# A change to a kernel

A Trainium2 kernel in Tile for eight cores. Each change is traced through the code before it is run; then its result is given, and at the end why.

## The inputs

From the reference program:

~~~python
D_MODEL = 1024
BATCH = 1
SEQ = 256
DEPTH = 2
CHUNK = 64
D_MIX = D_MODEL
D_POOL = D_MIX // 2
POOL_WINDOWS = (2, 4, 8, 16)
N_POOL_GROUPS = len(POOL_WINDOWS)
POOL_GROUP = D_POOL // N_POOL_GROUPS
D_MLSTM = D_MIX - D_POOL
N_MLSTM_HEADS = 4
MLSTM_HEAD_DIM = D_MLSTM // N_MLSTM_HEADS
CONV_WIDTH = 4
D_IN = D_POOL + 4 * D_MLSTM + 2 * N_MLSTM_HEADS
D_FF_DENSE = ((8 * D_MODEL // 3 + 127) // 128) * 128
N_EXPERTS = 8
TOP_K = 2
D_FF_EXPERT = 7 * D_MODEL // 2
N_DENSE_LAYERS = (DEPTH + 1) // 2
N_MOE_LAYERS = DEPTH // 2
ALPHA = (2 * DEPTH) ** 0.25
BETA = (8 * DEPTH) ** -0.25
LN_EPS = 1e-5
kernel_name = "hybrid_pool_mlstm_moe_deepnorm"
~~~

The reference program's inputs, by name, type and shape, before any split over the cores:

~~~text
x: bfloat16 [1, 256, 1024]
w_in: bfloat16 [2, 1024, 2568]
b_gates: bfloat16 [2, 8]
conv_w: bfloat16 [2, 4, 1024]
conv_b: bfloat16 [2, 1024]
pool_w: bfloat16 [2, 4, 128, 128]
pool_scale: bfloat16 [2, 512]
mlstm_g: bfloat16 [2, 512]
w_out: bfloat16 [2, 1024, 1024]
ln1_g: bfloat16 [2, 1024]
ln1_b: bfloat16 [2, 1024]
ln2_g: bfloat16 [2, 1024]
ln2_b: bfloat16 [2, 1024]
wg_dense: bfloat16 [1, 1024, 2816]
wu_dense: bfloat16 [1, 1024, 2816]
wd_dense: bfloat16 [1, 2816, 1024]
w_router: bfloat16 [1, 1024, 8]
b_router: bfloat16 [1, 8]
wg_exp: bfloat16 [1, 8, 1024, 3584]
wu_exp: bfloat16 [1, 8, 1024, 3584]
wd_exp: bfloat16 [1, 8, 3584, 1024]
~~~

## The kernel

This version passes the check below. Parts that the changes do not touch are left out, as marked.

~~~python
from concourse import mybir
import concourse.bass as bass
AF = mybir.ActivationFunctionType
ALU = mybir.AluOpType
AX = mybir.AxisListType
bf = mybir.dt.bfloat16
f32 = mybir.dt.float32
i32 = mybir.dt.int32
M8 = ("core_a", "core_b", "hbm")
ALPHA = 4.0 ** 0.25
EPS = 1e-5
LNEXP = "natural_log_exp_and_others"
GROUPS = [list(range(8))]
PUMPS = (0, 2, 8, 1, 11, 0, 3)
def input_shard_spec():
    return {
        "w_out": (None, None, M8),
        "wg_dense": (None, None, M8),
        "wu_dense": (None, None, M8),
        "wd_dense": (None, M8, None),
        "wg_exp": (None, None, None, "hbm"),
        "wu_exp": (None, None, None, "hbm"),
        "wd_exp": (None, None, "hbm", None),
    }
def kernel(tc, ins, outs):
    nc = tc.nc
    out = outs[0]
    V, S, G, T, SP = nc.vector, nc.scalar, nc.gpsimd, nc.tensor, nc.sync
    pid = nc.partition_id()
    hh = pid // 2
    pp = pid % 2
    NOSYNC = mybir.DependencyInfo(mybir.DependencyClass.NoSync, mybir.DependencyReason.DATA)
    SYNC = mybir.DependencyInfo(mybir.DependencyClass.Sync, mybir.DependencyReason.DATA)
    import contextlib
    es = contextlib.ExitStack()
    with es:
        cp = es.enter_context(tc.sbuf_pool(name="const", bufs=1))
        wp = es.enter_context(tc.sbuf_pool(name="wts", bufs=1))
        ap_ = es.enter_context(tc.sbuf_pool(name="act", bufs=1))
        tp = es.enter_context(tc.sbuf_pool(name="tmp", bufs=1))
        def ctile(shape, dt, name):
            return cp.tile(shape, dt, name=name)
        def act4(shape, dt, name):
            return ap_.tile(shape, dt, name=name, tag="act4", bufs=5)
        def tmp(shape, dt, name, tag=None, bufs=1):
            return tp.tile(shape, dt, name=name, tag=tag or name, bufs=bufs)
        queue, later, gates, sizes = [], [], [], []
        def load(dst, src, kb=256):
            i = SP.dma_start(out=dst, in_=src)
            depth = 6 if len(queue) < 9 else (3 if kb <= 256 else 2)
            if len(queue) >= depth:
                tc.add_manual_dep(i.ins, queue[-depth].ins.name, SYNC, reason="throttle")
            for g in gates:
                tc.add_manual_dep(i.ins, g.ins.name, SYNC, reason="exchange first")
            gates.clear()
            queue.append(i)
            return i
        def pump(n, gate=None):
            for _ in range(min(n, len(later))):
                load(*later.pop(0)())
            if gate is not None:
                gates.append(gate)
        x = ins["x"]
        xtok = act4([128, 2, 1024], bf, "xtok")
        for b in range(2):
            load(xtok[:, b], x[0, b * 128:(b + 1) * 128, :])
        gw = ctile([128, 2, 8, 8], bf, "gw")
        def load_gw(l):
            load(gw[:, l], ins["w_in"][l].rearrange("(k p) f -> p k f", p=128)[:, :, 2560:2568])
        load_gw(0)
        E0 = wp.tile([128, 8, 512], bf, name="E0", tag="s0")
        E1 = wp.tile([128, 8, 512], bf, name="E1", tag="s1")
        E2 = wp.tile([128, 4, 8, 128], bf, name="E2", tag="e2")
        def win(l, col):
            return ins["w_in"][l].rearrange("(k p) f -> p k f", p=128)[:, :, bass.ds(hh * 128 + col, 128)]
        def load_win(l, E):
            load(E[:, :, 0:128], win(l, 512))
            load(E[:, :, 128:256], win(l, 1024))
            load(E[:, :, 256:384], win(l, 1536))
            load(E2[:, l], win(l, 0))
            load(E[:, :, 384:512], win(l, 2048))
        load_win(0, E0)
        def load_wout(l):
            load(E2[:, 2 + l], ins["w_out"][l].rearrange("(k p) f -> p k f", p=128))
        load_wout(0)
        parC = ctile([96, 128], bf, "parC")
        parL = ctile([64, 128], bf, "parL")
        bgraw = ctile([128, 16], bf, "bgraw")
        pw = ctile([128, 2, 128], bf, "pw")
        S.dma_start(out=parC[0:64], in_=ins["conv_w"][:, :, :].rearrange("l j (c p) -> (l j c) p", p=128))
        S.dma_start(out=parC[64:80], in_=ins["conv_b"][:, :].rearrange("l (c p) -> (l c) p", p=128))
        S.dma_start(out=parC[80:88], in_=ins["pool_scale"][:, :].rearrange("l (c p) -> (l c) p", p=128))
        S.dma_start(out=parC[88:96], in_=ins["mlstm_g"][:, :].rearrange("l (c p) -> (l c) p", p=128))
        S.dma_start(out=bgraw[:], in_=ins["b_gates"][:, :].flatten().partition_broadcast(128))
        es.enter_context(tc.manual_schedule(engines={mybir.EngineType.PE}))
        ps = es.enter_context(contextlib.ExitStack())
        pA = ps.enter_context(tc.psum_pool(name="psA", bufs=1))
        def bank(shape, dt, name):
            return pA.tile(shape, dt, name=name, tag="b", bufs=7)
        def warm(n, t=None):
            if n:
                t = t if t is not None else pA.tile([128, 512], f32, name="wm", tag="f", bufs=1)
                for _ in range(n):
                    T.matmul(t[:], zerob[:, 0:128], zerob[:], start=True, stop=True)
# ... lines 105 to 127 left out
        hgb = ctile([128, 8], f32, "hgb")
        cw = lambda l, j, qk: hsel[:, l * 8 + j * 2 + qk: l * 8 + j * 2 + qk + 1]
        pcol = lambda i, l, k: par[:, i * 16 + l * 8 + k: i * 16 + l * 8 + k + 1]
        def sel_gates(l):
            V.tensor_copy(gsel[:, l].rearrange("p k (t o) -> p k t o", o=1), gw[:, l].rearrange("p k (t c) -> p k t c", c=4)[:, :, :, bass.ds(hh, 1)])
        def make_diag(l):
            for qk in range(2):
                for j in range(4):
                    V.tensor_scalar(diag[:, l, qk, j], identb[:], cw(l, j, qk), None, ALU.mult)
        ET = mybir.EngineType
        with tc.manual_schedule(engines={ET.PE, ET.DVE, ET.Pool}):
# ... lines 139 to 144 left out
            for i, nm in enumerate(("ln1_g", "ln1_b", "ln2_g", "ln2_b")):
                G.dma_start(out=parL[i * 16:(i + 1) * 16], in_=ins[nm][:, :].rearrange("l (c p) -> (l c) p", p=128))
            for l in range(2):
                G.dma_start(out=pw[:, l], in_=ins["pool_w"][l, bass.ds(hh, 1)].rearrange("o c d -> (o c) d"))
# ... lines 149 to 186 left out
        V.tensor_tensor(out=band[:], in0=bt[:], in1=xd[:], op=ALU.subtract)
        def seq_mm(items):
            n = len(items)
            for i, (o, l, r, st) in enumerate(items):
                T.matmul(o, l, r, start=st, stop=i == n - 1, skip_group_check=True)
        stc = ctile([128, 2, 2, 33], bf, "stc")
        G.memset(stc[:], 0.0)
        def exchange(rs, rb, nm, cc, sems, dst, S4):
            rq = tmp([128, 256], bf, "rq" + nm, "rqb")
            S.activation(rq[:], rb[:], AF.Square)
# ... lines 197 to 204 left out
            cc.remote_dma_broadcast_einops(S4[:], s4[:], remote_sem=sems[1], repeat="R p t -> S p R t")
            cc.wait_inc(sems[0], 16, acquire=[dst[:]])
            cc.wait_inc(sems[1], 16, acquire=[S4[:]])
        def open_block(outs_, n):
            blk = contextlib.ExitStack()
            cc = blk.enter_context(tc.collective(replica_groups=GROUPS, shared_outs=[o[:] for o in outs_], sems=n))
            return blk, cc
# ... lines 212 to 237 left out
        def gbcols(i, l, nm):
            t = tmp([128, 8, 33], bf, "gb" + nm, "gb")
            V.memset(t[:], 0.0)
            for z in range(2):
                V.tensor_copy(t[:, :, 32 * z:32 * z + 1], par[:, (i + z) * 16 + l * 8:(i + z) * 16 + l * 8 + 8].rearrange("p (k o) -> p k o", o=1))
            return t
        def fold(W, n, gb, sc, col):
            pf = pA.tile([33, 512], f32, name="pf", tag="f", bufs=1)
            for k in range(8):
                T.matmul(pf[:, 0:n], gb[:, k], W[:, k], start=k == 0, stop=k == 7)
            V.tensor_copy(sc[:, col:col + n], pf[:, 0:n])
        def own_norm(rown, rstd, mr, i, l, nm):
            pmr = bank([128, 256], f32, "pmr" + nm)
            for b in range(2):
                T.matmul(pmr[:, b * 128:(b + 1) * 128], mr[:, b:b + 1].to_broadcast([128, 128]), ident[:], start=b == 0, stop=b == 1, skip_group_check=True)
            h = tmp([128, 256], f32, "hown" + nm, "hown", 1)
            V.tensor_tensor(out=h[:], in0=rown[:], in1=rstd[:], op=ALU.mult)
            V.tensor_tensor(out=h[:], in0=h[:], in1=pmr[:], op=ALU.subtract)
            V.tensor_scalar(h[:], h[:], hgb[:, i * 2 + l: i * 2 + l + 1], hgb[:, (i + 1) * 2 + l:(i + 1) * 2 + l + 1], ALU.mult, ALU.add)
            return h
        def mixer(l, XT, E, ln, fill, mid=None, gap=None, pumps=(0, 0)):
            U = E2[:, l]
# ... lines 260 to 383 left out
            V.tensor_tensor_scan(mrep[:], psR[:], zeros[:], 0.0, ALU.max, ALU.max)
            mown = mrep[:, bass.ds(pp * 128, 128)]
            nm = tmp([128, 2, 128], f32, "nm")
            V.tensor_tensor(out=nm[:], in0=maskp[:], in1=mown.unsqueeze(1).to_broadcast([128, 2, 128]), op=ALU.subtract)
# ... lines 388 to 391 left out
            mrow = tmp([1, 128], f32, "mrow")
            V.tensor_copy(mrow[:], mrep[0:1, bass.ds(pp * 128, 128)])
            T.matmul(psM[:], mrow[:], ones[0:1, 0:1], start=True, stop=True)
            em = tmp([128, 1], f32, "em")
            V.tensor_tensor(out=em[:], in0=psM[:], in1=bcol[:, bass.ds(pp, 1)], op=ALU.add)
            V.tensor_scalar(em[:], em[:], -40.0, None, ALU.max)
            S.activation(em[:], em[:], AF.Exp, scale=-2.0)
            kq = tmp([128, 384], bf, "kq")
            cb = lambda z: hsel[:, 16 + 2 * l + z:17 + 2 * l + z]
            V.scalar_tensor_tensor(kq[:, 0:256], psC[:, 1], cb(1), sg[:, 0:256], ALU.add, ALU.mult)
            V.scalar_tensor_tensor(kq[:, 256:384], psC[:, 0, own], cb(0), sg[:, 256:384], ALU.add, ALU.mult)
            psS = bank([128, 2, 128], f32, "psS")
            for i in range(2):
# ... lines 405 to 419 left out
            V.tensor_scalar(dsq[:], dsq[:], dsq[:, 0:1], em[:, 0:1], ALU.mult, ALU.max)
            V.tensor_scalar(dn[:], dsq[:], EPS, mv[:, 1:2], ALU.mult, ALU.add)
            V.tensor_scalar(dn[:], dn[:], 1e-37, None, ALU.max)
            S.activation(dn[:], dn[:], AF.Ln)
            S.activation(dn[:], dn[:], AF.Exp, scale=-0.5)
            hn = tmp([128, 128], f32, "hnm")
            V.scalar_tensor_tensor(hn[:], psN[:, 0:128], mv[:, 0:1], so[:], ALU.subtract, ALU.mult)
            yb = tmp([128, 128], bf, "yb")
            V.tensor_scalar(yb[:], hn[:], dn[:, 0:1], None, ALU.mult)
            blks.append(opener())
            psY = bank([128, 128], bf, "psY")
            T.transpose(psY[:], yb[:], identb[:])
            ysl = V.tensor_scalar(ys[:, 1], psY[:], hsel[:, 22 + l:23 + l], None, ALU.mult)
            pump(pumps[0], ysl)
# ... lines 434 to 437 left out
            pump(pumps[1])
            fv = fill() if ln is None else fill(rstd, mr_)
            pX = bank([128, 256], f32, "pX")
            n = 0
            for j in range(2):
                for h in range(4):
                    T.matmul(pX[:].rearrange("p (a t) -> p a t", a=2), E2[:, 2 + l, j * 4 + h], yg[:, 2 * h:2 * h + 2, j], start=n == 0, stop=n == 7)
                    n += 1
            return blk, cc, pX, ((rstd, mr_, fv) if ln is not None else fv)
        xown = tmp([128, 256], f32, "xown")
        xg = tmp([128, 256], f32, "xg")
        V.tensor_copy(xown[:].rearrange("p (o t) -> p o t", o=1), xT[:, bass.ds(pid, 1), :])
        WG = wp.tile([128, 8, 352], bf, name="WG", tag="s2")
        WU = wp.tile([128, 8, 352], bf, name="WU", tag="s3")
        WD = wp.tile([128, 3, 1024], bf, name="WD", tag="s4")
        for z in range(4):
            load(WG[:, 2 * z:2 * z + 2], ins["wg_dense"][0].rearrange("(k p) f -> p k f", p=128)[:, 2 * z:2 * z + 2])
        for z in range(4):
            load(WU[:, 2 * z:2 * z + 2], ins["wu_dense"][0].rearrange("(k p) f -> p k f", p=128)[:, 2 * z:2 * z + 2])
        for z in range(3):
            n = 128 if z < 2 else 96
            load(WD[0:n, z], ins["wd_dense"][0, z * 128:z * 128 + n, :])
        load_gw(1)
        wr = ctile([128, 8, 8], bf, "wr")
        brow = ctile([128, 8], bf, "brow")
        lnrep = ctile([128, 4, 256], bf, "lnrep")
        gwr = ctile([128, 2, 8, 8], f32, "gwr")
        gws = ctile([128, 2, 8], f32, "gws")
        nse = ctile([128, 8], f32, "nse")
        ce = ctile([128, 8], f32, "ce")
        gwo = ctile([128, 9], bf, "gwo")
        gwf = ctile([128, 8], f32, "gwf")
        gwl = ctile([128, 8], bf, "gwl")
        def later_win(l, E):
            for dst, col in ((E[:, :, 0:128], 512), (E[:, :, 128:256], 1024), (E[:, :, 256:384], 1536), (E2[:, l], 0), (E[:, :, 384:512], 2048)):
                later.append(lambda dst=dst, col=col: (dst, win(l, col)))
            later.append(lambda: (E2[:, 2 + l], ins["w_out"][l].rearrange("(k p) f -> p k f", p=128)))
        later_win(1, E1)
        GUW, DW, slot_of = {}, {}, {}
        slots = ["x%d" % i for i in range(10)] + ["s2", "s3", "s4", "s0", "s1", "e2"] + ["x%d" % i for i in range(5)]
        def slot(shape, name):
            if name not in slot_of:
                slot_of[name] = wp.tile(shape, bf, name=name, tag=slots[len(slot_of)])
            return slot_of[name]
        def load_gu(j, z):
            GUW[j] = slot([128, 2, 8, 256], "gu_%d" % j)
            x_, c = j // 7, j % 7
            src = ins[("wg_exp", "wu_exp")[z]][0, bass.ds(hh + 4 * x_, 1), :, c * 256:(c + 1) * 256]
            return GUW[j][:, z], src.rearrange("o (k p) f -> p (o k) f", p=128), 512
        def load_d(j):
            h = (j % 2) * 2
            DW[j] = slot([128, 4, 1024], "d_%d" % (j // 2))[:, h:h + 2]
            x_, c = j // 7, j % 7
            src = ins["wd_exp"][0, bass.ds(hh + 4 * x_, 1), c * 256:(c + 1) * 256, :]
            return DW[j], src.rearrange("o (f p) d -> p (o f) d", p=128), 512
        for j in range(14):
            later.append(lambda j=j: load_gu(j, 0))
            later.append(lambda j=j: load_gu(j, 1))
            later.append(lambda j=j: load_d(j))
        SP.dma_start(out=wr[:], in_=ins["w_router"][0].rearrange("(k p) e -> p k e", p=128))
        SP.dma_start(out=brow[:], in_=ins["b_router"][0, :].partition_broadcast(128))
        for i, nm in enumerate(("ln1_g", "ln1_b", "ln2_g", "ln2_b")):
            SP.dma_start(out=lnrep[:, i], in_=ins[nm][1].rearrange("(q f) -> q f", q=4).unsqueeze(1).to_broadcast([4, 32, 256]))
        scf = tmp([33, 704], bf, "scf", "sc")
        gbs = []
        def mid0():
            psL = bank([128, 64], bf, "psL")
            T.transpose(psL[:], parL[:], identb[0:64, 0:64])
            V.tensor_copy(par[:, 0:64], psL[:])
            gbs.append(gbcols(0, 0, "10"))
        def fill0():
            V.tensor_copy(hgb[:].rearrange("p (m o) -> p m o", o=1), par[:, 0:64].rearrange("p (m c) -> p m c", c=8)[:, :, bass.ds(pid, 1)])
            V.tensor_scalar(xg[:], xown[:], ALPHA, hgb[:, 0:1], ALU.mult, ALU.mult)
            fold(WU, 352, gbs[0], scf, 352)
        ygs, blks = {}, []
        ygs[0] = act4([128, 8, 2, 128], bf, "yg0")
        R0 = act4([128, 8, 256], bf, "R0")
        S40 = tmp([128, 8, 4], f32, "S40")
        opener = lambda: open_block([ygs[0], R0, S40], 3)
        blk, cc, pX0, _ = mixer(0, xT, E0, None, fill0, mid0, lambda: fold(WG, 352, gbs[0], scf, 0), pumps=PUMPS[0:2])
        r0 = tmp([128, 256], f32, "r0", "rown", 2)
        rs = tmp([128, 256], bf, "rs0", "rs")
        V.scalar_tensor_tensor(rs[:], pX0[:], hgb[:, 0:1], xg[:], ALU.mult, ALU.add)
        rb = tmp([128, 256], bf, "rb0", "rb")
        V.scalar_tensor_tensor(rb[:], xown[:], ALPHA, pX0[:], ALU.mult, ALU.add)
        V.scalar_tensor_tensor(r0[:], xown[:], ALPHA, pX0[:], ALU.mult, ALU.add)
        exchange(rs, rb, "0", cc, cc.sems[1:], R0, S40)
        blk.close()
        pump(PUMPS[2])
        def router_params():
            for z in range(2):
                V.tensor_tensor(out=gwr[:, z], in0=wr[:], in1=par[:, z * 16 + 8:z * 16 + 16].unsqueeze(2).to_broadcast([128, 8, 8]), op=ALU.mult)
                V.tensor_reduce(gws[:, z], gwr[:, z].rearrange("p k e -> p e k"), axis=AX.X, op=ALU.add)
            pse = bank([128, 2, 8], f32, "pse")
            T.matmul(pse[:].rearrange("p z e -> p (z e)"), ones[:], gws[:].rearrange("p z e -> p (z e)"), start=True, stop=True)
            V.tensor_scalar(nse[:], pse[:, 0], -1.0, None, ALU.mult)
            V.tensor_tensor(out=ce[:], in0=pse[:, 1], in1=brow[:], op=ALU.add)
            V.memset(gwo[:], 1.0)
            V.tensor_copy(gwf[:].rearrange("p (o e) -> p o e", o=1), gwr[:, 0, bass.ds(pid, 1), :])
            V.tensor_copy(gwo[:, 0:8], gwf[:])
            V.tensor_tensor(out=gwl[:], in0=gwf[:], in1=gwo[:, 0:8], op=ALU.subtract)
# ... lines 539 to 543 left out
        V.tensor_copy(iotab[:], iota[:])
        V.tensor_scalar(trisb[:], dif[:, 128:256], 0.0, None, ALU.is_gt)
        FT = [(0, 128), (128, 128), (256, 96)]
        pg = []
        for j, (f0, n) in enumerate(FT):
            p = bank([128, 2, 256], f32, "pg%d" % j)
            pg.append(p)
            for z, W in enumerate((WG, WU)):
                for k in range(8):
                    T.matmul(p[0:n, z], W[:, k, f0:f0 + n], R0[:, k], start=z == 0 and k == 0, stop=False, skip_group_check=True)
            if j == 1:
                rstd0, _, st0, mr0, lexp = stats(S40, 0, "0")
                pre = S.preload_act_table_set("silu_and_others")
                tc.add_manual_dep(pre.ins, lexp.ins.name, NOSYNC, reason="table")
# ... lines 558 to 560 left out
        at = tmp([128, 3, 256], bf, "at")
# ... lines 562 to 571 left out
        tc.add_manual_dep(pre.ins, lastsilu.ins.name, NOSYNC, reason="table")
# ... lines 573 to 580 left out
        for i in range(4):
            fsl = (V.tensor_copy if i % 2 == 0 else S.copy)(fs[:, 2 * i:2 * i + 2], pf[i][:])
        pump(0, fsl)
        pump(PUMPS[3])
        fr = act4([128, 8, 256], bf, "fr")
        R2 = act4([128, 8, 256], bf, "R2")
# ... lines 587 to 598 left out
        rs2 = tmp([128, 256], bf, "rs2", "rs")
        V.scalar_tensor_tensor(rs2[:], pa[:], hgb[:, 4:5], hg0[:], ALU.mult, ALU.add)
        rb2 = tmp([128, 256], bf, "rb2", "rb")
        V.scalar_tensor_tensor(rb2[:], h0[:], ALPHA, pa[:], ALU.mult, ALU.add)
        V.scalar_tensor_tensor(r2[:], h0[:], ALPHA, pa[:], ALU.mult, ALU.add)
        warm(2)
        exchange(rs2, rb2, "2", cc, cc.sems[1:], R2, S42)
        blk.close()
        pump(PUMPS[4])
        warm(4)
        def fill1(rs_, m_):
            h = own_norm(r2, rs_, m_, 2, 0, "2")
            warm(4)
            return h
        ygs[1] = act4([128, 8, 2, 128], bf, "yg1")
        RT = act4([128, 8, 148], f32, "RT")
        opener = lambda: open_block([ygs[1], RT], 2)
        blk, cc, pX1, (_, _, x1) = mixer(1, R2, E1, (S42, 1, "2", sci), fill1, pumps=PUMPS[5:7])
        selT = ctile([128, 2, 32], bf, "selT")
        selB = ctile([128, 2, 32], bf, "selB")
        s16 = ctile([128, 16], f32, "s16")
        V.memset(selT[:], 0.0)
        V.memset(selB[:], 0.0)
        V.tensor_reduce(s16[:], ident[:].rearrange("p (r q) -> p q r", q=16), axis=AX.X, op=ALU.add)
        for b in range(2):
            V.tensor_copy(selT[:, b, b * 16:(b + 1) * 16], ident[:, bass.ds(pid * 16, 16)])
            V.tensor_copy(selB[:, b, b * 16:(b + 1) * 16], s16[:])
        gm = ctile([128, 128], f32, "gm")
        V.tensor_reduce(gm[:, 0:32], ident[:].rearrange("p (r q) -> p q r", q=32), axis=AX.X, op=ALU.add)
        V.tensor_scalar(gm[:, 0:32], gm[:, 0:32], 1.0 / 1024, None, ALU.mult)
        for q in range(1, 4):
            V.tensor_copy(gm[:, q * 32:(q + 1) * 32], gm[:, 0:32])
        rb1 = tmp([128, 256], bf, "rb1", "rb")
        V.scalar_tensor_tensor(rb1[:], x1[:], ALPHA, pX1[:], ALU.mult, ALU.add)
        r1 = tmp([128, 256], f32, "r1", "rown", 2)
        V.scalar_tensor_tensor(r1[:], x1[:], ALPHA, pX1[:], ALU.mult, ALU.add)
        rl1 = tmp([128, 256], bf, "rl1", "rs")
        V.tensor_tensor(out=rl1[:], in0=r1[:], in1=rb1[:], op=ALU.subtract)
        r1q = tmp([128, 256], bf, "r1q", "rqb")
        S.activation(r1q[:], rb1[:], AF.Square)
        ptk = bank([128, 2, 128], bf, "ptk")
        for b in range(2):
            T.transpose(ptk[:, b], rb1[:, b * 128:(b + 1) * 128], identb[:])
        pl = bank([128, 2, 10], f32, "pl")
        for b in range(2):
            bs = slice(b * 128, (b + 1) * 128)
            T.matmul(pl[:, b, 0:9], rb1[:, bs], gwo[:], start=b == 0, stop=False, skip_group_check=True)
            T.matmul(pl[:, b, 0:8], rb1[:, bs], gwl[:], start=False, stop=False, skip_group_check=True)
            T.matmul(pl[:, b, 9:10], r1q[:, bs], onesb[:, 0:1], start=False, stop=False, skip_group_check=True)
            T.matmul(pl[:, b, 0:9], rl1[:, bs], gwo[:], start=False, stop=b == 1, skip_group_check=True)
        rt = tmp([128, 148], f32, "rt")
        S.copy(rt[:, 0:128].bitcast(bf), ptk[:].rearrange("p b d -> p (b d)"))
        rtl = V.tensor_copy(rt[:, 128:148], pl[:].rearrange("p b s -> p (b s)"))
        pump(0, rtl)
        cc.remote_dma_broadcast_einops(RT[:], rt[:], remote_sem=cc.sems[1], repeat="R p f -> S p R f")
        cc.wait_inc(cc.sems[1], 16, acquire=[RT[:]])
        blk.close()
        pump(len(later))
        ps.close()
        pB = es.enter_context(tc.psum_pool(name="psB", bufs=1, reuse_waits="tile"))
        gu = [pB.tile([128, 2, 256], f32, name="gu%d" % i) for i in range(4)]
        yq = [pB.tile([128, 512], f32, name="yq%d" % i) for i in range(4)]
        for t in gu + yq[2:]:
            T.matmul((t[:].rearrange("p a t -> p (a t)") if t in gu else t[:]), zerob[:, 0:128], zerob[:], start=True, stop=True)
        tot = tmp([128, 2, 10], f32, "tot")
        V.tensor_reduce(tot[:].rearrange("p b s -> p (b s)"), RT[:, :, 128:148].rearrange("p r s -> p s r"), axis=AX.X, op=ALU.add)
        mu = tmp([128, 2], f32, "mu")
        V.tensor_scalar(mu[:], tot[:, :, 8], 1.0 / 1024, None, ALU.mult)
        vr = tmp([128, 2], f32, "vr")
        V.tensor_tensor(out=vr[:], in0=mu[:], in1=mu[:], op=ALU.mult)
        V.scalar_tensor_tensor(vr[:], tot[:, :, 9], 1.0 / 1024, vr[:], ALU.mult, ALU.subtract)
        V.tensor_scalar(vr[:], vr[:], 0.0, None, ALU.max)
        S.activation(vr[:], vr[:], AF.Ln, bias=epsc[:, 0:1])
        rsd = tmp([128, 2], f32, "rsd")
        S.activation(rsd[:], vr[:], AF.Exp, scale=-0.5)
        hT_tok = act4([128, 2, 1024], bf, "hT_tok")
        nmr = tmp([128, 2], f32, "nmr")
        V.scalar_tensor_tensor(nmr[:], mu[:], -1.0, rsd[:], ALU.mult, ALU.mult)
        for b in range(2):
            S.activation(hT_tok[:, b].rearrange("p (r d) -> p r d", r=8), RT[:].bitcast(bf)[:, :, b * 128:(b + 1) * 128], AF.Identity, scale=rsd[:, b:b + 1], bias=nmr[:, b:b + 1])
        lg = tmp([128, 2, 8], f32, "lg")
        mx = tmp([128, 2, 8], f32, "mx")
        for b in range(2):
            V.scalar_tensor_tensor(lg[:, b], nse[:], mu[:, b:b + 1], tot[:, b, 0:8], ALU.mult, ALU.add)
            V.scalar_tensor_tensor(lg[:, b], lg[:, b], rsd[:, b:b + 1], ce[:], ALU.mult, ALU.add)
            V.max(mx[:, b], lg[:, b])
        lo = tmp([128, 2, 2], f32, "lo")
        V.tensor_copy(lo[:].rearrange("p b (x o) -> p b x o", o=1), lg[:].rearrange("p b (x c) -> p b x c", c=4)[:, :, :, bass.ds(hh, 1)])
        sel = tmp([128, 2, 2], f32, "sel")
        V.tensor_tensor(out=sel[:], in0=lo[:], in1=mx[:, :, 1:2].to_broadcast([128, 2, 2]), op=ALU.is_ge)
        selb = tmp([128, 2, 2], bf, "selb")
        V.tensor_copy(selb[:], sel[:])
        psp = yq[1]
        mm = lambda o, a, r, st, sp: T.matmul(o, a, r, start=st, stop=sp, skip_group_check=True)
        mm(psp[:, 0:2], trisb[:], selb[:, 0], True, False)
        mm(psp[:, 2:4], trisb[:], selb[:, 1], False, False)
        mm(psp[:, 2:4], onesb[:], selb[:, 0], False, False)
        mm(psp[:, 4:6], onesb[:], selb[:, 0], False, False)
        mm(psp[:, 4:6], onesb[:], selb[:, 1], False, True)
        cnts = tmp([1, 6], i32, "cnts")
        V.tensor_scalar(cnts[0:1, 0:2], psp[0:1, 4:6], 1.0, None, ALU.max)
        pos = tmp([128, 6], f32, "pos")
        V.tensor_copy(pos[:], psp[:, 0:6])
        PBs = tmp([128, 2, 2, 2, 256], bf, "PBs", "dg")
        PB, PBw = PBs[:, 0], PBs[:, 1]
        for x_ in range(2):
            for b in range(2):
                V.tensor_scalar(PB[:, x_, b], iotab[:], pos[:, b * 2 + x_:b * 2 + x_ + 1], sel[:, b, x_:x_ + 1], ALU.is_equal, ALU.mult)
        wide = tmp([1, 2], f32, "wide")
        V.tensor_scalar(wide[:], pos[0:1, 4:6], 128.5, 511.0, ALU.is_gt, ALU.mult)
        V.tensor_scalar(cnts[0:1, 2:4], wide[:], 1.0, None, ALU.add)
        V.tensor_scalar(wide[:], pos[0:1, 4:6], 128.5, 127.0, ALU.is_gt, ALU.mult)
        V.tensor_scalar(cnts[0:1, 4:6], wide[:], 1.0, None, ALU.add)
        NR, WR = {}, {}
        for e, eng in (("t", T), ("v", V), ("s", S)):
            for x_ in range(2):
                rg = eng.value_load(cnts[0:1, x_:x_ + 1], min_val=1, max_val=256)
                NR[e, x_] = eng.shape_register(x_)
                eng.move_shape([NR[e, x_]], [[(1, rg)]])
            for x_ in range(2):
                rg = eng.value_load(cnts[0:1, 2 + x_:3 + x_], min_val=1, max_val=512)
                WR[e, x_] = eng.shape_register(2 + x_)
                eng.move_shape([WR[e, x_]], [[(1, rg)]])
        half_n = [T.value_load(cnts[0:1, 4 + x_:5 + x_], min_val=1, max_val=128) for x_ in range(2)]
        cwt = tmp([128, 2, 2], f32, "cwt")
        dl = tmp([128, 2, 2], f32, "dl")
        d2 = tmp([128, 2], f32, "d2")
        V.tensor_tensor(out=dl[:], in0=lo[:], in1=mx[:, :, 0:1].to_broadcast([128, 2, 2]), op=ALU.subtract)
        S.activation(cwt[:], dl[:], AF.Exp)
        V.tensor_tensor(out=d2[:], in0=mx[:, :, 1], in1=mx[:, :, 0], op=ALU.subtract)
        S.activation(d2[:], d2[:], AF.Exp)
        S.activation(d2[:], d2[:], AF.Ln, bias=1.0)
        lexp1 = S.activation(d2[:], d2[:], AF.Exp, scale=-1.0)
        V.tensor_tensor(out=cwt[:], in0=cwt[:], in1=d2[:].unsqueeze(2).to_broadcast([128, 2, 2]), op=ALU.mult)
        heT = [act4([128, 8, 256], bf, "heT%d" % x_) for x_ in range(2)]
        def gather(x_):
            tn, vn, sn = NR["t", x_], NR["v", x_], NR["s", x_]
            for k2 in range(4):
                pgt = gu[k2]
                for z in range(2):
                    k = k2 * 2 + z
                    for b in range(2):
                        T.matmul(pgt[:, z].shape_from_register(tn), hT_tok[:, b, k * 128:(k + 1) * 128], PB[:, x_, b].shape_from_register(tn), start=z == 0 and b == 0, stop=z == 1 and b == 1, skip_group_check=True)
                for z in range(2):
                    k = k2 * 2 + z
                    if z == 0:
                        V.tensor_scalar(heT[x_][:, k].shape_from_register(vn), pgt[:, z].shape_from_register(vn), pcol(0, 1, k), pcol(1, 1, k), ALU.mult, ALU.add)
                    else:
                        S.activation(heT[x_][:, k].shape_from_register(sn), pgt[:, z].shape_from_register(sn), AF.Identity, scale=pcol(0, 1, k), bias=pcol(1, 1, k))
        gather(0)
        gather(1)
        prs = yq[0]
        for dq in range(4):
            for b in range(2):
                T.matmul(prs[dq * 32:(dq + 1) * 32, 0:256], selT[:, b], hT_tok[:, b, dq * 256:(dq + 1) * 256], start=b == 0, stop=b == 1, skip_group_check=True)
        hres = tmp([128, 256], f32, "hres", "xown")
        V.tensor_copy(hres[:], prs[:, 0:256])
        pre = S.preload_act_table_set("silu_and_others")
        tc.add_manual_dep(pre.ins, lexp1.ins.name, NOSYNC, reason="table")
        yTs, yb = [], []
        for x_ in range(2):
            yTs.append(act4([128, 8, 256], bf, "yT_%d" % x_))
            G.memset(yTs[x_][:], 0.0)
            yb.append(act4([128, 2, 1024], bf, "yb_%d" % x_))
            G.memset(yb[x_][:, 1], 0.0)
        PT = tmp([128, 2, 2, 256], bf, "PT")
        aTs = {}
        rot = [0]
        def next_gu():
            rot[0] += 1
            return gu[(rot[0] - 1) % 4]
        def gate_up(i):
            x_, fi = i // 14, i % 14
            W, f, tn = GUW[x_ * 7 + fi // 2], fi % 2, NR["t", x_]
            vn, sn = NR["v", x_], NR["s", x_]
            p = next_gu()
            for z in range(2):
                for k in range(8):
                    T.matmul(p[:, z].shape_from_register(tn), W[:, z, k, f * 128:(f + 1) * 128], heT[x_][:, k].shape_from_register(tn),
                             start=z == 0 and k == 0, stop=z == 1 and k == 7, skip_group_check=True)
            g = tmp([128, 256], bf, "ms", "gsl", 3)
            act = S.activation(g[:], p[:, 0], AF.Silu)
            aT = tmp([128, 256], bf, "aT", bufs=6)
            V.tensor_tensor(out=aT[:], in0=g[:], in1=p[:, 1], op=ALU.mult)
            aTs[i] = aT
            return act
        def down(i):
            x_, fi = i // 14, i % 14
            d, f, tn = DW[x_ * 7 + fi // 2], fi % 2, NR["t", x_]
            aT = aTs.pop(i)
            for c in range(8):
                T.matmul(yq[c // 2][:, (c % 2) * 256:(c % 2 + 1) * 256].shape_from_register(tn), d[:, f, c * 128:(c + 1) * 128], aT[:].shape_from_register(tn),
                         start=fi == 0 and c % 2 == 0, stop=fi == 13 and c % 2 == 1, skip_group_check=True)
            if fi == 13:
                vn, sn = NR["v", x_], NR["s", x_]
                for c in range(8):
                    src, dst = yq[c // 2][:, (c % 2) * 256:(c % 2 + 1) * 256], yTs[x_][:, c]
                    if c % 2 == 0:
                        V.tensor_copy(dst.shape_from_register(vn), src.shape_from_register(vn))
                    else:
                        S.activation(dst.shape_from_register(sn), src.shape_from_register(sn), AF.Copy)
        def token_major(x_, banks):
            T.move_shape([NR["t", 0]], [[(1, half_n[x_])]])
            y, vw, sw = yb[x_], WR["v", x_], WR["s", x_]
            for h in range(2):
                pb = banks[h][:].bitcast(bf)
                for c in range(4):
                    T.transpose(pb[:, c * 128:(c + 1) * 128], yTs[x_][:, h * 4 + c, 0:128], identb[:])
                (V.tensor_copy if h == 0 else S.copy)(y[:, 0, h * 512:(h + 1) * 512], pb[:, 0:512])
            for h in range(2):
                pb = banks[2 + h]
                for c in range(4):
                    T.matmul(pb[:, c * 128:(c + 1) * 128].shape_from_register(NR["t", 0]), yTs[x_][:, h * 4 + c, 128:256], identb[:].shape_from_register(NR["t", 0]),
                             start=c == 0, stop=c == 3, skip_group_check=True)
                if h == 0:
                    V.tensor_copy(y[:, 1, 0:512].shape_from_register(vw), pb[:].shape_from_register(vw))
                else:
                    S.activation(y[:, 1, 512:1024].shape_from_register(sw), pb[:].shape_from_register(sw), AF.Copy)
        sbank = {}
        def scatter(q, x_):
            b, dh = q // 2, q % 2
            if q not in sbank:
                sbank[q] = next_gu()[:].rearrange("p a t -> p (a t)")
            pv, tw = sbank[q], WR["t", x_]
            T.matmul(pv, PT[:, x_, 0, b * 128:(b + 1) * 128], yb[x_][:, 0, dh * 512:(dh + 1) * 512], start=x_ == 0, stop=False, skip_group_check=True)
            T.matmul(pv.shape_from_register(tw), PT[:, x_, 1, b * 128:(b + 1) * 128], yb[x_][:, 1, dh * 512:(dh + 1) * 512].shape_from_register(tw), start=False, stop=x_ == 1, skip_group_check=True)
        todo = []
        for i in range(28):
            lastsilu = gate_up(i)
            todo.append(i)
            if i == 0:
                for x_ in range(2):
                    for b in range(2):
                        V.tensor_scalar(PBw[:, x_, b], PB[:, x_, b], cwt[:, b, x_:x_ + 1], None, ALU.mult)
                ptt = yq[1][:].bitcast(bf)
                for x_ in range(2):
                    for st_ in range(2):
                        for b in range(2):
                            o = (x_ * 2 + st_) * 256 + b * 128
                            T.transpose(ptt[:, o:o + 128], PBw[:, x_, b, st_ * 128:(st_ + 1) * 128], identb[:])
                V.tensor_copy(PT[:].rearrange("p x s t -> p (x s t)"), ptt[:])
            if i == 18:
                token_major(0, [next_gu()[:].rearrange("p a t -> p (a t)") for _ in range(4)])
            if i != 17:
                while todo and i - todo[0] >= 3:
                    down(todo.pop(0))
        for q in range(4):
            if todo:
                down(todo.pop(0))
            scatter((0, 2, 1, 3)[q], 0)
        token_major(1, yq)
        V.tensor_tensor(out=hres[:], in0=hres[:], in1=lnrep[:, 0], op=ALU.mult)
        V.tensor_tensor(out=hres[:], in0=hres[:], in1=lnrep[:, 1], op=ALU.add)
        V.tensor_scalar(hres[:], hres[:], ALPHA, None, ALU.mult)
        pre = S.preload_act_table_set(LNEXP)
        tc.add_manual_dep(pre.ins, lastsilu.ins.name, NOSYNC, reason="table")
        os_ = act4([128, 2, 1024], bf, "os")
        for q in (0, 2, 1, 3):
            b, dh = q // 2, q % 2
            scatter(q, 1)
            (V.tensor_copy if b == 0 else S.copy)(os_[:, b, dh * 512:(dh + 1) * 512], sbank[q])
        orv = act4([128, 2, 1024], bf, "orv")
        oe = act4([128, 8, 256], bf, "oe")
        blk, cc = open_block([orv, oe], 2)
        cc.remote_dma_broadcast_einops(orv[:], os_[:], remote_sem=cc.sems[0], rearrange="R (S q) b f -> S (R q) b f")
        cc.wait_inc(cc.sems[0], 16, acquire=[orv[:]])
        pfi = yq[0]
        for dq in range(4):
            for b in range(2):
                T.matmul(pfi[dq * 32:(dq + 1) * 32, 0:256], selB[:, b], orv[:, b, dq * 256:(dq + 1) * 256], start=b == 0, stop=b == 1, skip_group_check=True)
        rf = tmp([128, 256], f32, "rf", "mean")
        st = tmp([128, 2], f32, "stf")
        V.scalar_tensor_tensor(rf[:], pfi[:, 0:256], 1.0, hres[:], ALU.mult, ALU.add, accum_out=st[:, 0:1])
        rq = tmp([128, 256], f32, "rq", "rstd")
        S.activation(rq[:], rf[:], AF.Square, accum_out=st[:, 1:2])
        pst = yq[1]
        T.matmul(pst[:, 0:2], gm[:], st[:], start=True, stop=True)
        mvf = tmp([128, 2], f32, "mvf")
        V.tensor_copy(mvf[:], pst[:, 0:2])
        vf = tmp([128, 1], f32, "vf")
        V.tensor_tensor(out=vf[:], in0=mvf[:, 0:1], in1=mvf[:, 0:1], op=ALU.mult)
        V.tensor_tensor(out=vf[:], in0=mvf[:, 1:2], in1=vf[:], op=ALU.subtract)
# ... lines 881 to 884 left out
        of = tmp([128, 256], bf, "of")
        V.scalar_tensor_tensor(of[:], rf[:], vf[:, 0:1], lnrep[:, 3], ALU.mult, ALU.add)
        cc.remote_dma_broadcast_einops(oe[:], of[:], remote_sem=cc.sems[1], repeat="R p f -> S p R f")
        cc.wait_inc(cc.sems[1], 16, acquire=[oe[:]])
        blk.close()
        n = 0
        for dq in range(4):
            for b in range(2):
                (SP, S)[n % 2].dma_start(out=out[0, b * 128:(b + 1) * 128, dq * 256:(dq + 1) * 256].rearrange("(r q) f -> q r f", q=16),
                                        in_=oe[dq * 32 + b * 16:dq * 32 + b * 16 + 16])
                n += 1
~~~

## The check

Each version is built for the chip and then run in the instruction-level simulator with its race detector on. The run must end, and the outputs must be finite and agree with the reference within bounds. A version can fail by a data race, a semaphore race, a deadlock, NaN or inf, wrong values, a read of memory that it has not written, or a refusal by the build. The simulator fills memory that was never written with NaN and refuses most reads of bytes that still belong to an earlier tile. Tile gives a tile its slot at its first write; tiles of one tag take their slots in the order in which the code first writes them, while other ready work may be reordered; a deadlock over slots is found when the kernel is built.

## Change 1, to the kernel above

~~~diff
--- before.py
+++ after.py
@@ -11,7 +11,7 @@
 EPS = 1e-5
 LNEXP = "natural_log_exp_and_others"
 GROUPS = [list(range(8))]
-PUMPS = (0, 2, 8, 1, 11, 0, 3)
+PUMPS = (0, 2, 14, 4, 21, 0, 5)
 def input_shard_spec():
     return {
         "w_out": (None, None, M8),
@@ -44,10 +44,10 @@
             return ap_.tile(shape, dt, name=name, tag="act4", bufs=5)
         def tmp(shape, dt, name, tag=None, bufs=1):
             return tp.tile(shape, dt, name=name, tag=tag or name, bufs=bufs)
-        queue, later, gates, sizes = [], [], [], []
-        def load(dst, src, kb=256):
+        queue, later, gates, free = [], [], [], []
+        def load(dst, src):
             i = SP.dma_start(out=dst, in_=src)
-            depth = 6 if len(queue) < 9 else (3 if kb <= 256 else 2)
+            depth = 6 if len(queue) < 9 or free else 4
             if len(queue) >= depth:
                 tc.add_manual_dep(i.ins, queue[-depth].ins.name, SYNC, reason="throttle")
             for g in gates:
@@ -479,21 +479,23 @@
             if name not in slot_of:
                 slot_of[name] = wp.tile(shape, bf, name=name, tag=slots[len(slot_of)])
             return slot_of[name]
-        def load_gu(j, z):
+        def load_gu(j, z, kh):
             GUW[j] = slot([128, 2, 8, 256], "gu_%d" % j)
             x_, c = j // 7, j % 7
-            src = ins[("wg_exp", "wu_exp")[z]][0, bass.ds(hh + 4 * x_, 1), :, c * 256:(c + 1) * 256]
-            return GUW[j][:, z], src.rearrange("o (k p) f -> p (o k) f", p=128), 512
-        def load_d(j):
+            src = ins[("wg_exp", "wu_exp")[z]][0, bass.ds(hh + 4 * x_, 1), kh * 512:(kh + 1) * 512, c * 256:(c + 1) * 256]
+            return GUW[j][:, z, kh * 4:(kh + 1) * 4], src.rearrange("o (k p) f -> p (o k) f", p=128)
+        def load_d(j, f):
             h = (j % 2) * 2
             DW[j] = slot([128, 4, 1024], "d_%d" % (j // 2))[:, h:h + 2]
-            x_, c = j // 7, j % 7
-            src = ins["wd_exp"][0, bass.ds(hh + 4 * x_, 1), c * 256:(c + 1) * 256, :]
-            return DW[j], src.rearrange("o (f p) d -> p (o f) d", p=128), 512
+            x_, r = j // 7, (j % 7) * 256 + f * 128
+            src = ins["wd_exp"][0, bass.ds(hh + 4 * x_, 1), r:r + 128, :]
+            return DW[j][:, f], src.rearrange("o p d -> (o p) d")
         for j in range(14):
-            later.append(lambda j=j: load_gu(j, 0))
-            later.append(lambda j=j: load_gu(j, 1))
-            later.append(lambda j=j: load_d(j))
+            for z in range(2):
+                for kh in range(2):
+                    later.append(lambda j=j, z=z, kh=kh: load_gu(j, z, kh))
+            for f in range(2):
+                later.append(lambda j=j, f=f: load_d(j, f))
         SP.dma_start(out=wr[:], in_=ins["w_router"][0].rearrange("(k p) e -> p k e", p=128))
         SP.dma_start(out=brow[:], in_=ins["b_router"][0, :].partition_broadcast(128))
         for i, nm in enumerate(("ln1_g", "ln1_b", "ln2_g", "ln2_b")):
@@ -653,6 +655,7 @@
         cc.remote_dma_broadcast_einops(RT[:], rt[:], remote_sem=cc.sems[1], repeat="R p f -> S p R f")
         cc.wait_inc(cc.sems[1], 16, acquire=[RT[:]])
         blk.close()
+        free.append(True)
         pump(len(later))
         ps.close()
         pB = es.enter_context(tc.psum_pool(name="psB", bufs=1, reuse_waits="tile"))
@@ -704,22 +707,24 @@
         for x_ in range(2):
             for b in range(2):
                 V.tensor_scalar(PB[:, x_, b], iotab[:], pos[:, b * 2 + x_:b * 2 + x_ + 1], sel[:, b, x_:x_ + 1], ALU.is_equal, ALU.mult)
-        wide = tmp([1, 2], f32, "wide")
-        V.tensor_scalar(wide[:], pos[0:1, 4:6], 128.5, 511.0, ALU.is_gt, ALU.mult)
-        V.tensor_scalar(cnts[0:1, 2:4], wide[:], 1.0, None, ALU.add)
-        V.tensor_scalar(wide[:], pos[0:1, 4:6], 128.5, 127.0, ALU.is_gt, ALU.mult)
-        V.tensor_scalar(cnts[0:1, 4:6], wide[:], 1.0, None, ALU.add)
         NR, WR = {}, {}
         for e, eng in (("t", T), ("v", V), ("s", S)):
             for x_ in range(2):
                 rg = eng.value_load(cnts[0:1, x_:x_ + 1], min_val=1, max_val=256)
                 NR[e, x_] = eng.shape_register(x_)
                 eng.move_shape([NR[e, x_]], [[(1, rg)]])
-            for x_ in range(2):
-                rg = eng.value_load(cnts[0:1, 2 + x_:3 + x_], min_val=1, max_val=512)
-                WR[e, x_] = eng.shape_register(2 + x_)
-                eng.move_shape([WR[e, x_]], [[(1, rg)]])
-        half_n = [T.value_load(cnts[0:1, 4 + x_:5 + x_], min_val=1, max_val=128) for x_ in range(2)]
+        def wide_registers():
+            wide = tmp([1, 2], f32, "wide")
+            V.tensor_scalar(wide[:], pos[0:1, 4:6], 128.5, 511.0, ALU.is_gt, ALU.mult)
+            V.tensor_scalar(cnts[0:1, 2:4], wide[:], 1.0, None, ALU.add)
+            V.tensor_scalar(wide[:], pos[0:1, 4:6], 128.5, 127.0, ALU.is_gt, ALU.mult)
+            V.tensor_scalar(cnts[0:1, 4:6], wide[:], 1.0, None, ALU.add)
+            for e, eng in (("t", T), ("v", V), ("s", S)):
+                for x_ in range(2):
+                    rg = eng.value_load(cnts[0:1, 2 + x_:3 + x_], min_val=1, max_val=512)
+                    WR[e, x_] = eng.shape_register(2 + x_)
+                    eng.move_shape([WR[e, x_]], [[(1, rg)]])
+            return [T.value_load(cnts[0:1, 4 + x_:5 + x_], min_val=1, max_val=128) for x_ in range(2)]
         cwt = tmp([128, 2, 2], f32, "cwt")
         dl = tmp([128, 2, 2], f32, "dl")
         d2 = tmp([128, 2], f32, "d2")
@@ -731,10 +736,10 @@
         lexp1 = S.activation(d2[:], d2[:], AF.Exp, scale=-1.0)
         V.tensor_tensor(out=cwt[:], in0=cwt[:], in1=d2[:].unsqueeze(2).to_broadcast([128, 2, 2]), op=ALU.mult)
         heT = [act4([128, 8, 256], bf, "heT%d" % x_) for x_ in range(2)]
-        def gather(x_):
+        def gather(x_, k2s):
             tn, vn, sn = NR["t", x_], NR["v", x_], NR["s", x_]
-            for k2 in range(4):
-                pgt = gu[k2]
+            for k2 in k2s:
+                pgt = next_gu()
                 for z in range(2):
                     k = k2 * 2 + z
                     for b in range(2):
@@ -745,14 +750,18 @@
                         V.tensor_scalar(heT[x_][:, k].shape_from_register(vn), pgt[:, z].shape_from_register(vn), pcol(0, 1, k), pcol(1, 1, k), ALU.mult, ALU.add)
                     else:
                         S.activation(heT[x_][:, k].shape_from_register(sn), pgt[:, z].shape_from_register(sn), AF.Identity, scale=pcol(0, 1, k), bias=pcol(1, 1, k))
-        gather(0)
-        gather(1)
-        prs = yq[0]
-        for dq in range(4):
-            for b in range(2):
-                T.matmul(prs[dq * 32:(dq + 1) * 32, 0:256], selT[:, b], hT_tok[:, b, dq * 256:(dq + 1) * 256], start=b == 0, stop=b == 1, skip_group_check=True)
+        rot = [0]
+        def next_gu():
+            rot[0] += 1
+            return gu[(rot[0] - 1) % 4]
+        gather(0, range(4))
         hres = tmp([128, 256], f32, "hres", "xown")
-        V.tensor_copy(hres[:], prs[:, 0:256])
+        def residual():
+            prs = next_gu()[:].rearrange("p a t -> p (a t)")
+            for dq in range(4):
+                for b in range(2):
+                    T.matmul(prs[dq * 32:(dq + 1) * 32, 0:256], selT[:, b], hT_tok[:, b, dq * 256:(dq + 1) * 256], start=b == 0, stop=b == 1, skip_group_check=True)
+            V.tensor_copy(hres[:], prs[:, 0:256])
         pre = S.preload_act_table_set("silu_and_others")
         tc.add_manual_dep(pre.ins, lexp1.ins.name, NOSYNC, reason="table")
         yTs, yb = [], []
@@ -763,10 +772,6 @@
             G.memset(yb[x_][:, 1], 0.0)
         PT = tmp([128, 2, 2, 256], bf, "PT")
         aTs = {}
-        rot = [0]
-        def next_gu():
-            rot[0] += 1
-            return gu[(rot[0] - 1) % 4]
         def gate_up(i):
             x_, fi = i // 14, i % 14
             W, f, tn = GUW[x_ * 7 + fi // 2], fi % 2, NR["t", x_]
@@ -837,6 +842,12 @@
                             o = (x_ * 2 + st_) * 256 + b * 128
                             T.transpose(ptt[:, o:o + 128], PBw[:, x_, b, st_ * 128:(st_ + 1) * 128], identb[:])
                 V.tensor_copy(PT[:].rearrange("p x s t -> p (x s t)"), ptt[:])
+            if 5 <= i < 9:
+                gather(1, [i - 5])
+            if i == 10:
+                residual()
+            if i == 11:
+                half_n = wide_registers()
             if i == 18:
                 token_major(0, [next_gu()[:].rearrange("p a t -> p (a t)") for _ in range(4)])
             if i != 17:
~~~

### Trace

1. The hunks, in order.
 - `PUMPS` becomes `(0, 2, 14, 4, 21, 0, 5)`: how many entries of `later` go out at each point.
 - `load`: the `kb` argument goes, `sizes` becomes `free`, and the throttle depth becomes 6 or 4.
 - `load_gu`, `load_d`: each expert load is split in two (halves of k, or one f row block); tags x0..x9, s2.., e2 of `wp`.
 - `free.append(True)` before the last pump.
 - `wide_registers()` wraps the writes of `cnts[0:1, 2:6]` and the WR/half_n register loads, called at i == 11.
 - `gather(x_, k2s)` takes its banks from `next_gu()`; `gather(0)` stays in front, `gather(1, [i - 5])` runs at i = 5..8.
 - `residual()` uses a gu bank instead of `yq[0]`, called at i == 10.
 - `rot`/`next_gu` move up.
 The moved gather touches `heT[1]` and `hT_tok`, both of tag act4 with `bufs=5`.

2. Pump counts. `later` holds 5 + 1 = 6 mixer entries, then 14 × 6 = 84 expert entries. Pumps before the final one: 0+2+14+4+21+0+5 = 46, so 40 expert entries: j = 0..5 take 36, and the other 4 are the gate/up quarters of j = 6. Before the change, 25 − 6 = 19 entries of the thirds: 18 for j = 0..5 and one of `gu_6`. Slots are named in the order gu_0, d_0, gu_1, gu_2, d_1, gu_3, gu_4, d_2, gu_5, gu_6, which are x0..x9. The eleventh, `d_3` on s2, is first touched by the final pump in both versions. Does an early pump reach a slot holding WG? No: the 46th entry ends at x9. E1 and its weights are the first six, sent by 2 + 14 before mixer 1. Closed.

3. Split loads. For `load_gu`, source rows `kh*512:(kh+1)*512` rearranged with p=128 give k = 4, and the destination `GUW[j][:, z, kh*4:(kh+1)*4]` is [128, 4, 256]. Over kh = 0, 1 and z = 0, 1 all of [2, 8, 256] is covered. For `load_d`, r = c*256 + f*128; the destination `DW[j][:, f]` is [128, 1024] and `o p d -> (o p) d` gives 128 × 1024. j = 13, f = 1: r = 6*256 + 128 = 1664, ending at 1792 = D_FF_EXPERT/2, the hbm shard. In bounds. `DW[j]` is rebound to the same slice each time. Tuples now have two entries, matching `load(dst, src)`. The printed lines use no `sizes`.

4. Throttle. Depth 4 or 6 only names an earlier SP load, so the edge points backwards on the same queue. No cycle there.

5. `wide_registers`. Its reads are `pos[0:1, 4:6]`, its writes `cnts[0:1, 2:6]`, both tiles alive from `cnts`/`pos` on. The first users of WR and half_n are `token_major(0, ...)` at i == 18, and 11 < 18. `half_n` is assigned in the enclosing function and read by closure, so the name is bound by then. Shape registers 2 and 3 were not in use between. Closed.

6. Banks. `gather(0)` takes gu 0..3, rot = 4. gate_up(0) gets gu[0], gate_up(4) gu[0], gate_up(5) gu[1], gather(1,[0]) gu[2], gate_up(6) gu[3], gather(1,[1]) gu[0], gate_up(7) gu[1], gather(1,[2]) gu[2], gate_up(8) gu[3], gather(1,[3]) gu[0]. `residual` writes four 32-partition blocks with start at b == 0; the Trainium skill's PSUM page says such a first matmul clears bits only over the bank and the quadrants written, so the four do not disturb each other. `heT[1]` is first needed by gate_up(14), after i = 8. Data order looks right.

7. Slots of act4. Question: who gets the five slots, now that `heT[1]` is written later? First writes in code order after `RT`:
 - `hT_tok`: the two S.activation calls.
 - `heT0`: `gather(0, range(4))`.
 - `yT_0`, `yb_0`, `yT_1`, `yb_1`: the `G.memset` calls in the `for x_ in range(2)` loop.
 - `heT1`: `gather(1, [0])` inside the 28-trip loop, at i = 5.
 The list `heT = [act4(...) ...]` creates `heT1` earlier, but a slot comes at first write. So the order is hT_tok, heT0, yT_0, yb_0, yT_1, yb_1, heT1. Before the change, heT1 stood third.

8. Who frees what. Grant every earlier tile (RT, R2, ygs and so on) released. Five slots then hold hT_tok, heT0, yT_0, yb_0, yT_1. The sixth, yb_1, needs one of them released by its last access:
 - hT_tok: last read in `residual()` at i == 10, and before that by gather(1) at i = 5..8.
 - heT0: last read by `gate_up(13)`.
 - yT_0: read by `token_major(0)` at i == 18.
 - yb_0: read by `scatter(q, 0)` after the loop.
 - yT_1: read by `token_major(1, yq)`, later still.
 The earliest possible releases are hT_tok and heT0.

9. Can either come before heT1 has a slot? PE runs in written order (`tc.manual_schedule(engines={mybir.EngineType.PE})` is entered on `es`). The matmuls of gather(1,[0]) write gu[2] and those of gather(1,[1]) gu[0]; these need no heT1 slot. But their evacuations, `V.tensor_scalar(heT[x_][:, k]...)` and `S.activation(heT[x_][:, k]...)`, write heT1. gather(1,[2]) at i = 7 takes gu[2] again, and must wait for that evacuation. So PE cannot pass i = 7: `residual()` at i = 10 is never reached and hT_tok stays held; gate_up(13) is never reached and heT0 stays held.

10. The cycle: the evacuation of gather(1,[0]) needs a slot for heT1; tiles of one tag are first written in code order, so it stands behind yb_1's `G.memset(yb[x_][:, 1], 0.0)`; that needs hT_tok or heT0 released; both need PE past i = 7; that needs the evacuation. Could heT1 overtake yb_1? Even then all five slots are held by hT_tok, heT0, yT_0, yb_0, yT_1, so heT1 finds none. Moving the memsets is also not open to the scheduler under the ordering rule.

11. Test against the old order: hT_tok, heT0, heT1, yT_0, yb_0 filled five slots; yT_1 waited for hT_tok, whose gather(1) and residual needed no further act4 slot; yb_1 waited for heT0, freed by gate_up(13). No cycle there, so the fault comes from moving gather(1) behind the memsets.

12. Weighing. Loads, register moves and banks close. The act4 cycle follows from printed lines alone, on every schedule, and is met while slots are assigned, before any data could be wrong. The forecast is a deadlock over the slots of act4, found by the build.

Verdict before the run: it deadlocks (chance of passing: 4 in 100).

### Result

The version deadlocked.

~~~text
concourse.bass_interp.DeadlockException: Deadlock detected!
Tile yb_1_1358 (needed by I-1359, InstMemset from kernel.py::772) is waiting for a slot of tag 'act4' of pool 'act' (bufs=5); all of that tag's slots are held by hT_tok_1209, heT0_1324, yT_0_1352, yT_1_1356, yb_0_1354.
Tile gu_13_1173 (needed by I-1174, InstDMACopy from kernel.py::49) is waiting for a slot of tag 'x4' of pool 'wts' (bufs=1); all of that tag's slots are held by d_1_805.
If the tiles on a line above must be live at the same time, raise bufs= for their tag or give some of them another tag.
Core 0, ins I-1175, InstDMACopy from kernel.py::49 deadlocked waiting for instruction I-1174, InstDMACopy from kernel.py::49 to start in instruction I-1175
Core 0, ins I-1176, InstDMACopy from kernel.py::49 deadlocked waiting for instruction I-1175, InstDMACopy from kernel.py::49 to start in instruction I-1176
Core 0, ins I-1514, InstTensorScalarPtr from kernel.py::750 deadlocked waiting for instruction I-1359, InstMemset from kernel.py::772 to start in instruction I-1514
Core 0, ins I-1515, InstActivation from kernel.py::752 deadlocked waiting for instruction I-1514, InstTensorScalarPtr from kernel.py::750 to complete in instruction I-1515
Core 0, ins I-1515, InstActivation from kernel.py::752 deadlocked waiting for instruction I-1359, InstMemset from kernel.py::772 to start in instruction I-1515
Core 0, ins I-1548, InstTensorScalarPtr from kernel.py::750 deadlocked waiting for instruction I-1359, InstMemset from kernel.py::772 to start in instruction I-1548
Core 0, ins I-1549, InstActivation from kernel.py::752 deadlocked waiting for instruction I-1548, InstTensor
~~~

## Trying a fix

Step 10 of the trace found this fault: I-1359 is the `yb_1` memset behind five held `act4` slots, and I-1514 and I-1515 are the `heT1` evacuations waiting for it. `gu_13`, waiting for `d_1` on `x4`, is the stopped matmul queue's consequence. The message is cut after I-1549.

~~~diff
--- before.py
+++ after.py
@@ -766,9 +766,10 @@
         tc.add_manual_dep(pre.ins, lexp1.ins.name, NOSYNC, reason="table")
         yTs, yb = [], []
-        for x_ in range(2):
-            yTs.append(act4([128, 8, 256], bf, "yT_%d" % x_))
-            G.memset(yTs[x_][:], 0.0)
-            yb.append(act4([128, 2, 1024], bf, "yb_%d" % x_))
-            G.memset(yb[x_][:, 1], 0.0)
+        def output_tiles():
+            for x_ in range(2):
+                yTs.append(act4([128, 8, 256], bf, "yT_%d" % x_))
+                G.memset(yTs[x_][:], 0.0)
+                yb.append(act4([128, 2, 1024], bf, "yb_%d" % x_))
+                G.memset(yb[x_][:, 1], 0.0)
         PT = tmp([128, 2, 2, 256], bf, "PT")
         aTs = {}
@@ -845,4 +846,6 @@
             if 5 <= i < 9:
                 gather(1, [i - 5])
+            if i == 8:
+                output_tiles()
             if i == 10:
                 residual()
~~~

The first writes become `hT_tok`, `heT0`, `heT1`, `yT_0`, `yb_0`, which fill five slots. `yT_1` then takes a slot after `residual()` at i == 10 and `yb_1` after `gate_up(13)`; neither waits for itself. `yT_0` is first used by `down(13)` at i == 16, after the call at i == 8. The count of tiles and the space stay as they were. What remains is a fault in the moved banks, registers or loads that the deadlock hid. Chance of passing: 87 in 100.

The patched version passed the check.

The run confirms that `output_tiles()` after `gather(1, [3])` removes the slot cycle, and that the banks, registers and split loads which the deadlock had hidden pass in the simulator; the patched version was not run on a chip. The patch cures the fault and keeps the delayed gather. Against change 1 as written, `yT_0` and `yb_0` can no longer be cleared before `heT1` has its slot. It is not the only mend that the printed code allows: moving only the memsets of `yT_1` and `yb_1` behind the gather would give `heT1` the fifth slot. That variant was not run.

## Why change 1 failed

The rule comes from the section on the check and from `bufs=5` in `act4`: a tile takes its slot at its first write, and first writes of one tag go in code order. In the kernel before the change, both calls of `gather` stood in front of the memsets, so `heT1` had its slot before `yT_0` asked for one, and the two tiles that had to wait needed only releases that PE could reach.

On a chip. The build stops while the instructions are being ordered, so no program exists and nothing reaches a chip.

The trace in hindsight. Steps 7 to 10 decided it, and they hold: the first-write order, the five holders, and PE stopping at `gather(1, [2])`. Recounted: 46 entries pumped, of which 40 are expert entries; the gu rotation in step 6 holds. Step 11's account of the old order stands, and the patched version restores that order of slots. The failing run stopped at the build, so it settled nothing on the loads, registers or banks of steps 3 to 6; the patched version, which leaves those lines as they are, supports them in the simulator.

To carry over. When a consumer or producer of a tile is moved past other first writes of the same pool tag, list the new first-write order against `bufs`. For each tile that must wait for a slot, check that the last use of some tile holding a slot can be reached without the waiting tile and without any tile behind it in that order.
